# A change to a kernel

A Trainium2 kernel in Tile. Each change is traced through the code before it is run; then its result is given, and at the end why.

## The inputs

From the reference program:

~~~python
D_MODEL = 1024
BATCH = 1
SEQ = 1024
DEPTH = 1
D_CONV = D_MODEL
CONV_WIDTH = 3
HEAD_DIM = 64
HEADS_PER_GROUP = 8
DILATED_GROUPS = ((128, 1), (512, 4), (2048, 16))
N_ATTN_HEADS = HEADS_PER_GROUP * len(DILATED_GROUPS)
D_ATTN = N_ATTN_HEADS * HEAD_DIM
D_ATTN_OUT = HEADS_PER_GROUP * HEAD_DIM
BLOCK = 128
ROT_DIM = HEAD_DIM // 4
ROPE_THETA = 500000.0
PEER_HEADS = 8
PEER_N_KEYS = 128
PEER_N_EXPERTS = PEER_N_KEYS * PEER_N_KEYS
PEER_TOPK = 16
PEER_D_HALF = 128
PEER_D_QUERY = 2 * PEER_D_HALF
PEER_CHUNK = 128
RMS_EPS = 1e-6
kernel_name = "hybrid_gatedconv_dilatedattn_peer"
_drawn_inputs = setup_inputs
def setup_inputs(seed: int = 0) -> dict:
    key = jax.random.key(seed)
    ks = jax.random.split(key, 16)
    f32 = jnp.float32
    d_in = 3 * D_CONV + 3 * D_ATTN + 2 * D_MODEL
    x = jax.random.normal(ks[0], (BATCH, SEQ, D_MODEL), f32)
    offset = jax.random.randint(ks[1], (BATCH, 1), 0, 1024, dtype=jnp.int32)
    positions = (offset + jnp.arange(SEQ, dtype=jnp.int32)[None, :]).astype(jnp.int32)
    norm_mix = 1.0 + 0.01 * jax.random.normal(ks[2], (DEPTH, D_MODEL), f32)
    w_in = jax.random.normal(ks[3], (DEPTH, D_MODEL, d_in), f32) * D_MODEL ** -0.5
    conv_w = jax.random.normal(ks[4], (DEPTH, CONV_WIDTH, D_CONV), f32) * CONV_WIDTH ** -0.5
    w_conv_out = jax.random.normal(ks[5], (DEPTH, D_CONV, D_MODEL), f32) * D_CONV ** -0.5
    w_attn_out = jax.random.normal(ks[6], (DEPTH, D_ATTN_OUT, D_MODEL), f32) * D_ATTN_OUT ** -0.5
    gate_bias = 0.01 * jax.random.normal(ks[7], (DEPTH, 2, D_MODEL), f32)
    w_out = jax.random.normal(ks[8], (DEPTH, D_MODEL, D_MODEL), f32) * D_MODEL ** -0.5
    norm_ffn = 1.0 + 0.01 * jax.random.normal(ks[9], (DEPTH, D_MODEL), f32)
    peer_w_query = jax.random.normal(ks[10], (DEPTH, D_MODEL, PEER_HEADS * PEER_D_QUERY), f32) * D_MODEL ** -0.5
    peer_sub_keys = jax.random.normal(ks[11], (DEPTH, PEER_HEADS, 2, PEER_N_KEYS, PEER_D_HALF), f32) * PEER_D_HALF ** -0.5
    peer_down = jax.random.normal(ks[12], (DEPTH, PEER_N_EXPERTS, D_MODEL), f32) * D_MODEL ** -0.5
    peer_up = jax.random.normal(ks[13], (DEPTH, PEER_N_EXPERTS, D_MODEL), f32) * PEER_HEADS ** -0.5
    final_norm = 1.0 + 0.01 * jax.random.normal(ks[14], (D_MODEL,), f32)
    return {"x": x, "positions": positions, "norm_mix": norm_mix, "w_in": w_in,
            "conv_w": conv_w, "w_conv_out": w_conv_out, "w_attn_out": w_attn_out,
            "gate_bias": gate_bias, "w_out": w_out, "norm_ffn": norm_ffn,
            "peer_w_query": peer_w_query, "peer_sub_keys": peer_sub_keys,
            "peer_down": peer_down, "peer_up": peer_up, "final_norm": final_norm}
def setup_inputs(seed=0):
    import zlib
    import numpy as np
    out = dict(_drawn_inputs(seed))
    spreads = {}
    factors = {'norm_mix': 8.796,
     'gate_bias': 24.18,
     'norm_ffn': 200.0,
     'final_norm': 188.709,
     'w_attn_out': 4.257}
    for name, (base, spread) in spreads.items():
        noise = np.random.default_rng([zlib.crc32(name.encode()), seed]).standard_normal(out[name].shape)
        drawn = base * np.exp(spread * noise) if base else spread * noise
        out[name] = __import__('jax').numpy.asarray(drawn.astype(out[name].dtype))
    for name, factor in factors.items():
        out[name] = (out[name] * factor).astype(out[name].dtype)
    return out
~~~

## The kernel

This version passes the check below. Lines that stand in the diff are not repeated here, as marked.

~~~python
from contextlib import ExitStack
import concourse.bass as bass
import concourse.tile as tile
from concourse import mybir
from concourse.masks import make_identity
from concourse._compat import with_exitstack
F32 = mybir.dt.float32
F32R = mybir.dt.float32r
I32 = mybir.dt.int32
U32 = mybir.dt.uint32
AF = mybir.ActivationFunctionType
ALU = mybir.AluOpType
AX = mybir.AxisListType
PSUM = bass.MemoryType.PSUM
P = 128
T = 1024
TH = 512
D = 1024
KD = D // P
EPS = 1e-6
NEG = -1.0e30
LOW = -3.0e38
# ... lines 23 to 45 stand in the diff
        return m8.tile([P, 4, TH], F32R, tag="big", name=name)
    ident = const.tile([P, P], F32, name="ident")
    make_identity(nc, ident)
    ones = const.tile([P, P], F32, name="ones")
    V.memset(ones, 1.0)
    diff = const.tile([P, P], F32, name="diff")
    G.iota(diff, pattern=[[1, P]], base=0, channel_multiplier=-1, allow_small_or_imprecise_dtypes=True)
    band = const.tile([P, 2, P], F32, name="band")
    V.tensor_scalar(band[:, 0], diff, 0.0, NEG, op0=ALU.is_lt, op1=ALU.mult)
    V.tensor_scalar(band[:, 1], diff, 0.0, NEG, op0=ALU.is_gt, op1=ALU.mult)
    di = const.tile([P, P], I32, name="di")
    G.iota(di, pattern=[[1, P]], base=P, channel_multiplier=-1)
    V.tensor_scalar(di, di, 3, None, op0=ALU.bitwise_and)
    V.tensor_copy(diff, di)
    comb = const.tile([P, 2, P], F32, name="comb")
    V.tensor_scalar(comb[:, 0], diff, 0.0, NEG, op0=ALU.not_equal, op1=ALU.mult)
    V.tensor_tensor(comb[:, 1], comb[:, 0], band[:, 1], op=ALU.min)
    io16 = const.tile([P, 16], F32, name="io16")
    G.iota(io16, pattern=[[1, 16]], base=0, channel_multiplier=0, allow_small_or_imprecise_dtypes=True)
    sel = const.tile([8, 4, P], F32, name="sel")
    G.iota(sel, pattern=[[-2, 4], [-1, 2], [0, 64]], base=0, channel_multiplier=1,
           allow_small_or_imprecise_dtypes=True)
    V.tensor_scalar(sel, sel, 0.0, None, op0=ALU.is_equal)
    rc = const.tile([P, 2], F32, name="rc")
    nc.sync.dma_start(rc, rotc)
    nmix = const.tile([P, KD], F32, name="nmix")
    nc.sync.dma_start(nmix, norm_mix)
    cw = const.tile([P, KD, 3], F32, name="cw")
# ... lines 74 to 92 stand in the diff
        hi = wp.tile([P, n, D // n], F32R, tag="hi", name="hi")
        S.copy(hi, raw)
        lo = wp.tile([P, n, D // n], F32R, tag="lo", name="lo")
        G.tensor_tensor(lo, raw, hi.bitcast(F32), op=ALU.subtract)
        return hi, lo
    def mm3(ps, l, r, first, last):
        PE.matmul(ps, l[0], r[0], start=first, stop=False)
        PE.matmul(ps, l[0], r[1], start=False, stop=False)
        PE.matmul(ps, l[1], r[0], start=False, stop=last)
    def split(hi, lo, src, eng=None):
        S.copy(hi, src)
        (eng or V).tensor_tensor(lo, src, hi.bitcast(F32), op=ALU.subtract)
    def project(w, act, nk=KD):
        ps = pj.tile([P, TH], F32, tag="pj", name="ps")
        for k in range(nk):
            mm3(ps, (w[0][:, k], w[1][:, k]), (act[0][k // 4][:, k % 4], act[1][k // 4][:, k % 4]),
                k == 0, k == nk - 1)
        return ps
    def rstd_of(y, ss, t1):
        V.tensor_scalar(ss, ss, 1.0 / D, EPS, op0=ALU.mult, op1=ALU.add)
        S.sqrt(t1, ss)
        V.reciprocal(y, t1)
        V.tensor_tensor(t1, y, y, op=ALU.mult)
# ... lines 116 to 121 stand in the diff
        return t.rearrange("p (r i) -> p i r", r=4)
    def token_order(t, g):
        if g == 0:
            return t
        return t.rearrange("p (i r) -> p i r", r=4)
    def mixer(half):
        t0 = half * TH
        xh = [big("xh0"), big("xh1")]
        for a in range(2):
            nc.sync.dma_start(xh[a], xT[:, 4 * a:4 * a + 4, t0:t0 + TH])
        pss = pj.tile([P, TH], F32, tag="pj", name="pss")
        for k in range(KD):
            sq = w2k.tile([P, TH], F32, tag="t0", name="sq")
            S.activation(sq, xh[k // 4][:, k % 4], AF.Square)
            PE.matmul(pss, ones, sq, start=(k == 0), stop=(k == KD - 1))
        rs = w2k.tile([P, TH], F32, tag="Sn", bufs=1, name="rs")
        t1 = w2k.tile([P, TH], F32, tag="t1", name="t1")
        ss = w2k.tile([P, TH], F32, tag="t2", bufs=1, name="ss")
        V.tensor_copy(ss, pss)
        rstd_of(rs, ss, t1)
        uhi, ulo = [bigr("uhi0"), bigr("uhi1")], [bigr("ulo0"), bigr("ulo1")]
        for k in range(KD):
            u = w2k.tile([P, TH], F32, tag="t0", name="u")
            V.scalar_tensor_tensor(u, xh[k // 4][:, k % 4], nmix[:, k:k + 1], rs, op0=ALU.mult, op1=ALU.mult)
            split(uhi[k // 4][:, k % 4], ulo[k // 4][:, k % 4], u)
        U = (uhi, ulo)
        pi = w2k.tile([P, TH], I32, tag="t1", name="pi")
        nc.sync.dma_start(pi, pos[:, t0:t0 + TH].to_broadcast([P, TH]))
        ang = w2k.tile([P, TH], F32, tag="t2", bufs=1, name="ang")
        V.tensor_copy(ang, pi)
        V.tensor_scalar(ang, ang, rc[:, 0:1], None, op0=ALU.mult)
        nn = w2k.tile([P, TH], F32, tag="t1", name="nn")
        V.tensor_scalar(nn, ang, 0.15915494309189535, MAGIC, op0=ALU.mult, op1=ALU.add)
        V.tensor_scalar(nn, nn, MAGIC, None, op0=ALU.subtract)
        V.scalar_tensor_tensor(ang, nn, -TWO_PI_1, ang, op0=ALU.mult, op1=ALU.add)
        V.scalar_tensor_tensor(ang, nn, -TWO_PI_2, ang, op0=ALU.mult, op1=ALU.add)
        V.tensor_scalar(ang, ang, 3.1415925, -3.1415925, op0=ALU.min, op1=ALU.max)
        Sn = w2k.tile([P, TH], F32, tag="Sn", bufs=1, name="Sn")
        S.activation(Sn, ang, AF.Sin)
        V.tensor_scalar(Sn, Sn, rc[:, 1:2], None, op0=ALU.mult)
        ab = w2k.tile([P, TH], F32, tag="t1", name="ab")
        S.activation(ab, ang, AF.Abs)
        Cn = w2k.tile([P, TH], F32, tag="Cn", bufs=1, name="Cn")
        S.activation(Cn, ab, AF.Sin, bias=halfpi, scale=-1.0)
        swap = list(range(8, 16)) + list(range(8)) + list(range(16, 32))
        def rotate(dst, ps, g):
            raw = w2k.tile([P, TH], F32, tag="t0", name="rraw")
            S.copy(raw, ps)
            sw = w2k.tile([P, TH], F32, tag="t1", name="sw")
# ... lines 171 to 184 stand in the diff
                w = weights(w_v[g, k2], 2)
                for kk in range(2):
                    k = 2 * k2 + kk
                    for b in range(4):
                        def tok(u):
                            a = u[k // 4][:, k % 4]
                            if g == 0:
# ... lines 192 to 197 stand in the diff
                kp, vp = big("kp"), big("vp")
                nc.sync.dma_start(kp, kv_d[g - 1, 0])
                nc.sync.dma_start(vp, kv_d[g - 1, 1])
            n_t = big("n_t")
            N.append(n_t)
            nm = sm.tile([P, 4, 8], F32, tag=f"nm{g}", bufs=1, name="nm")
            ll = sm.tile([P, 4, 8], F32, tag=f"ll{g}", bufs=1, name="ll")
            stats.append((nm, ll))
            mask = comb if g == 2 else band
            for hp in range(4):
                pv = ppv.tile([P, 4, P], F32, tag="pv", name="pv")
                for b2, e in ((0, 0), (0, 1), (2, 0), (2, 1)):
                    h = 2 * hp + e
                    pr = slice(64 * e, 64 * e + 64)
                    vs = slice(64 * h, 64 * h + 64)
# ... lines 213 to 233 stand in the diff
                                               scalar=LOW, op0=ALU.add, op1=ALU.max, accum_out=mx[:, j:j + 1])
                    V.tensor_scalar(nm[:, b2:b2 + 2, h], mx, -0.125, None, op0=ALU.mult)
                    for j in range(2):
                        b = b2 + j
                        o = 0 if prev[j] else 1
                        S.activation(pm[:, j, o:], pm[:, j, o:], AF.Exp, bias=nm[:, b, h:h + 1], scale=0.125,
# ... lines 240 to 249 stand in the diff
                else:
                    S.copy(token_order(n_t[:, hp], g), natural(pvf, g))
            if half == 0:
                if g == 0:
                    G.tensor_copy(kprev, k_t[:, :, 3 * P:])
                    G.tensor_copy(vprev, v_t[:, 3])
                else:
                    nc.sync.dma_start(kv_d[g - 1, 0], k_t)
                    nc.sync.dma_start(kv_d[g - 1, 1], v_t)
        rws = []
        rbuf = [big("rbuf0"), big("rbuf1")]
        for g in range(3):
            pair = []
            for j in range(2):
                ps = psc.tile([P, TH], F32, tag="sc", name="pst")
                for b in range(4):
                    PE.transpose(ps[:8, b * P:b * P + P], stats[g][j][:, b], ident)
                rt = rbuf[j][:8, g]
                if g == 0:
                    V.tensor_copy(rt, ps[:8])
                else:
                    V.tensor_copy(token_order(rt, g), natural(ps[:8], g))
                pair.append(rt)
            rws.append(pair)
        low = rbuf[0][:8, 3]
        V.tensor_tensor(low, rws[0][0], rws[1][0], op=ALU.min)
        V.tensor_tensor(low, low, rws[2][0], op=ALU.min)
        den = rbuf[1][:8, 3]
        for g in range(3):
            a, l = rws[g]
            V.tensor_tensor(a, low, a, op=ALU.subtract)
            S.activation(a, a, AF.Exp)
            if g == 0:
                V.tensor_tensor(den, a, l, op=ALU.mult)
            else:
                V.tensor_tensor(l, a, l, op=ALU.mult)
                V.tensor_tensor(den, den, l, op=ALU.add)
        V.reciprocal(den, den)
        for g in range(3):
            V.tensor_tensor(rws[g][0], rws[g][0], den, op=ALU.mult)
        ohi, olo = bigr("ohi"), bigr("olo")
        for hp in range(4):
            acc = w2k.tile([P, TH], F32, tag="t0", name="oacc")
            for g in range(3):
                pb = psc.tile([P, TH], F32, tag="sc", name="pb")
                PE.matmul(pb, sel[:, hp], rws[g][0], start=True, stop=True)
                if g == 0:
                    V.tensor_tensor(acc, N[g][:, hp], pb, op=ALU.mult)
                else:
                    tt = w2k.tile([P, TH], F32, tag="t1", name="ott")
# ... lines 300 to 322 stand in the diff
        for c in range(KD):
            sg = []
            for j in range(2):
                pg = project(weights(w_proj[48 + 8 * j + c]), U)
                s1 = w2k.tile([P, TH], F32, tag="t0" if j == 0 else "t1", name="s1")
                S.activation(s1, pg, AF.Sigmoid, bias=gb[:, j, c:c + 1])
                sg.append(s1)
            py = project(weights(w_conv_out[c]), Y)
            dst = mg[c // 4][:, c % 4]
            V.tensor_tensor(dst, sg[0], py, op=ALU.mult)
            raw = wp.tile([P, 4, P], F32, tag="raw", name="rawa")
            nc.sync.dma_start(raw, w_attn_out[c])
            hi = wp.tile([P, 4, P], F32R, tag="hi", name="hia")
            lo = wp.tile([P, 4, P], F32R, tag="lo", name="loa")
            split(hi, lo, raw, G)
# ... lines 338 to 349 stand in the diff
            po = [pj.tile([P, TH], F32, tag="pj", name=f"po{tt}") for tt in range(4)]
            for k2 in range(4):
                w = weights(w_out[n, k2], 2)
                for kk in range(2):
                    k = 2 * k2 + kk
                    for tt in range(4):
# ... lines 356 to 373 stand in the diff
            for tt in range(4):
# ... lines 375 to 466 stand in the diff
                row = gt.tile([P, D], F32, tag="row", name="rowu")
# ... lines 468 to 483 stand in the diff
    from concourse.bass_utils import run_bass_kernel_spmd
    i = {n: np.asarray(a) for n, a in inputs.items()}
    x = i["x"][0]
    w_in = i["w_in"][0]
    proj = np.concatenate([w_in[:, :6144], w_in[:, 7680:]], axis=1)
    def chunks(w, k):
        return w.reshape(k, P, -1, P).transpose(2, 1, 0, 3)
    def moving(w):
        return w.reshape(4, 2, P, -1, TH).transpose(3, 0, 2, 1, 4)
    inv = np.array([1.0, 500000.0 ** -0.125, 500000.0 ** -0.25, 500000.0 ** -0.375, 500000.0 ** -0.5,
                    500000.0 ** -0.625, 500000.0 ** -0.75, 500000.0 ** -0.875], np.float32)
    rotc = np.zeros((P, 2), np.float32)
    for b in (0, 64):
        rotc[b:b + 8, 0] = inv
        rotc[b + 8:b + 16, 0] = inv
        rotc[b:b + 8, 1] = -1.0
        rotc[b + 8:b + 16, 1] = 1.0
    arrays = {
        "x": x,
        "xT": x.reshape(T, KD, P).transpose(2, 1, 0),
        "pos": i["positions"],
        "rotc": rotc,
        "norm_mix": i["norm_mix"].reshape(KD, P).T,
        "w_proj": chunks(proj, KD),
        "w_v": moving(w_in[:, 6144:7680]),
        "conv_w": i["conv_w"][0].reshape(3, KD, P).transpose(2, 1, 0),
        "w_conv_out": chunks(i["w_conv_out"][0], KD),
        "w_attn_out": chunks(i["w_attn_out"][0], 4),
        "gate_bias": i["gate_bias"][0].reshape(2, KD, P).transpose(2, 0, 1),
        "w_out": moving(i["w_out"][0]),
        "norm_ffn": i["norm_ffn"].reshape(1, D),
# ... lines 515 to 520 stand in the diff
    arrays = {f"in_{n}": np.ascontiguousarray(a) for n, a in arrays.items()}
    nc = bacc.Bacc("TRN2", target_bir_lowering=False, num_devices=1)
    args = [nc.dram_tensor(n, a.shape, mybir.dt.from_np(a.dtype), kind="ExternalInput").ap()
            for n, a in arrays.items()]
    out = nc.dram_tensor("out_0", (T, D), F32, kind="ExternalOutput").ap()
    with tile.TileContext(nc) as tc:
        hybrid_layer(tc, *args, out)
    r = run_bass_kernel_spmd(nc, [arrays], core_ids=[0])
    return r.results[0]["out_0"].reshape(1, T, D)
~~~

## The check

Each version is built for the chip and then run in the instruction-level simulator with its race detector on. The run must end, and the outputs must be finite and agree with the reference within bounds. A version can fail by a data race, a semaphore race, a deadlock, NaN or inf, wrong values, a read of memory that it has not written, or a refusal by the build. The simulator fills memory that was never written with NaN and refuses most reads of bytes that still belong to an earlier tile. Tile gives a tile its slot at its first write; tiles of one tag take their slots in the order in which the code first writes them, while other ready work may be reordered; a deadlock over slots is found when the kernel is built.

## Change 1, to the kernel above

~~~diff
--- before.py
+++ after.py
@@ -23,23 +23,29 @@
 TWO_PI_1 = 6.28125
 TWO_PI_2 = 1.935307179586476925286767e-3
 MAGIC = 12582912.0
+BIGS = 12
+ROWS = 4
+TC = 32
+NB = 4
+PACE = 1.95
 @with_exitstack
 def hybrid_layer(ctx, tc, x, xT, pos, rotc, norm_mix, w_proj, w_v, conv_w, w_conv_out, w_attn_out,
-                 gate_bias, w_out, norm_ffn, w_query, sub_keys, down, up, final_norm, out):
+                 gate_bias, w_out, norm_ffn, w_query, sub_keys, down, down_t, up, final_norm, out):
     nc = tc.nc
     V, S, G, PE = nc.vector, nc.scalar, nc.gpsimd, nc.tensor
     const = ctx.enter_context(tc.tile_pool(name="const", bufs=1))
-    m8 = ctx.enter_context(tc.tile_pool(name="m8", bufs=12))
+    m8 = ctx.enter_context(tc.tile_pool(name="m8", bufs=BIGS))
     wp = ctx.enter_context(tc.tile_pool(name="wp", bufs=2))
-    w2k = ctx.enter_context(tc.tile_pool(name="w2k", bufs=2))
-    sm = ctx.enter_context(tc.tile_pool(name="sm", bufs=2))
-    tk = ctx.enter_context(tc.tile_pool(name="tk", bufs=1))
-    gt = ctx.enter_context(tc.tile_pool(name="gt", bufs=4))
+    gt = ctx.enter_context(tc.tile_pool(name="gt", bufs=ROWS))
+    ex = ctx.enter_context(tc.tile_pool(name="ex", bufs=1))
     pj = ctx.enter_context(tc.tile_pool(name="pj", bufs=4, space=PSUM))
     psc = ctx.enter_context(tc.tile_pool(name="psc", bufs=2, space=PSUM))
     ppt = ctx.enter_context(tc.tile_pool(name="ppt", bufs=1, space=PSUM))
     ppv = ctx.enter_context(tc.tile_pool(name="ppv", bufs=1, space=PSUM))
     dram = ctx.enter_context(tc.tile_pool(name="dram", bufs=1, space=bass.MemoryType.DRAM))
+    mix = ExitStack()
+    w2k = mix.enter_context(tc.tile_pool(name="w2k", bufs=2))
+    sm = mix.enter_context(tc.tile_pool(name="sm", bufs=2))
     def big(name):
         return m8.tile([P, 4, TH], F32, tag="big", name=name)
     def bigr(name):
@@ -74,19 +80,22 @@
     nc.sync.dma_start(cw, conv_w)
     gb = const.tile([P, 2, KD], F32, name="gb")
     nc.sync.dma_start(gb, gate_bias)
-    nffn = const.tile([P, D], F32, name="nffn")
-    nc.sync.dma_start(nffn, norm_ffn.to_broadcast([P, D]))
-    nfin = const.tile([P, D], F32, name="nfin")
-    nc.sync.dma_start(nfin, final_norm.to_broadcast([P, D]))
     halfpi = const.tile([P, 1], F32, name="halfpi")
     V.memset(halfpi, 1.5707963267948966)
     carry = const.tile([P, KD, 2], F32, name="carry")
     V.memset(carry, 0.0)
-    kprev = const.tile([P, 4, P], F32, name="kprev")
-    vprev = const.tile([P, TH], F32, name="vprev")
+    iota = const.tile([P, P], F32, name="iota")
+    G.iota(iota, pattern=[[1, P]], base=0, channel_multiplier=0, allow_small_or_imprecise_dtypes=True)
+    kprev = sm.tile([P, 4, P], F32, bufs=1, name="kprev")
+    vprev = sm.tile([P, TH], F32, bufs=1, name="vprev")
     kv_d = dram.tile([2, 2, P, 4, TH], F32, name="kv_d")
     h1_d = dram.tile([T, D], F32, name="h1_d")
     u2_d = dram.tile([T, D], F32, name="u2_d")
+    g_d = dram.tile([TH // TC, P, P, TC], F32, name="g_d")
+    def row_scale(src):
+        g = wp.tile([P, D], F32, tag="raw", name="grow")
+        nc.sync.dma_start(g, src.to_broadcast([P, D]))
+        return g
     def weights(src, n=8):
         raw = wp.tile([P, n, D // n], F32, tag="raw", name="raw")
         nc.sync.dma_start(raw, src)
@@ -116,6 +125,9 @@
         V.tensor_tensor(t1, t1, ss, op=ALU.mult)
         V.tensor_scalar(t1, t1, -0.5, 1.5, op0=ALU.mult, op1=ALU.add)
         V.tensor_tensor(y, y, t1, op=ALU.mult)
+    def tokrow(tiles, tt):
+        return tiles[tt // 2].rearrange("p a b -> p (a b)")[:, (tt % 2) * D:(tt % 2) * D + D]
+    result = {}
     def natural(t, g):
         if g == 0:
             return t
@@ -171,14 +183,20 @@
             V.stream_shuffle(sw, raw, swap)
             G.tensor_tensor(sw, sw, Sn, op=ALU.mult)
             V.tensor_tensor(raw, raw, Cn, op=ALU.mult)
-            V.tensor_tensor(natural(dst, g), token_order(raw, g), token_order(sw, g), op=ALU.add)
+            for r, d in dst:
+                V.tensor_tensor(natural(d, g), token_order(raw[r], g), token_order(sw[r], g), op=ALU.add)
         N = []
         stats = []
         for g in range(3):
-            q_t, k_t = big("q_t"), big("k_t")
+            q_t, k_t = [big("q_t0"), big("q_t1")], big("k_t")
+            for e in range(2):
+                G.memset(q_t[e][64 - 64 * e:128 - 64 * e], 0.0)
             for hp in range(4):
-                rotate(q_t[:, hp], project(weights(w_proj[24 + 4 * g + hp]), U), g)
-                rotate(k_t[:, hp], project(weights(w_proj[36 + 4 * g + hp]), U), g)
+                rotate([(slice(64 * e, 64 * e + 64), q_t[e][64 * e:64 * e + 64, hp]) for e in range(2)],
+                       project(weights(w_proj[24 + 4 * g + hp]), U), g)
+                yield 6.0
+                rotate([(slice(0, P), k_t[:, hp])], project(weights(w_proj[36 + 4 * g + hp]), U), g)
+                yield 6.0
             v_t = big("v_t")
             pv4 = [pj.tile([P, TH], F32, tag="pj", name=f"pv{b}") for b in range(4)]
             for k2 in range(4):
@@ -192,6 +210,7 @@
                                 return a[:, b * P:b * P + P]
                             return a.rearrange("p (i r) -> p r i", r=4)[:, b]
                         mm3(pv4[b], (tok(uhi), tok(ulo)), (w[0][:, kk], w[1][:, kk]), k == 0, k == KD - 1)
+                yield 5.3
             for b in range(4):
                 S.copy(v_t[:, b], pv4[b])
             if half == 1 and g > 0:
@@ -213,21 +232,21 @@
                     prev = []
                     for b in (b2, b2 + 1):
                         if g > 0:
-                            prev.append((kp[pr, hp, b * P:b * P + P], vp[:, b, vs]) if half else None)
+                            prev.append((kp[:, hp, b * P:b * P + P], vp[:, b, vs]) if half else None)
                         elif b > 0:
-                            prev.append((k_t[pr, hp, (b - 1) * P:b * P], v_t[:, b - 1, vs]))
+                            prev.append((k_t[:, hp, (b - 1) * P:b * P], v_t[:, b - 1, vs]))
                         else:
-                            prev.append((kprev[pr, hp], vprev[:, vs]) if half else None)
+                            prev.append((kprev[:, hp], vprev[:, vs]) if half else None)
                     sc = psc.tile([P, 2, 2, P], F32, tag="sc", name="sc")
-                    pm = sm.tile([P, 2, 2, P], F32, tag="pm", bufs=3, name="pm")
+                    pm = sm.tile([P, 2, 2, P], F32, tag="pm", bufs=2, name="pm")
                     mx = sm.tile([P, 2], F32, tag="mx", bufs=3, name="mx")
                     pt = ppt.tile([P, 2, 2, P], F32, tag="pt", name="pt")
                     pts = sm.tile([P, 2, 2, P], F32, tag="pts", name="pts")
                     for j in range(2):
                         bs = slice((b2 + j) * P, (b2 + j) * P + P)
                         if prev[j]:
-                            PE.matmul(sc[:, j, 0], q_t[pr, hp, bs], prev[j][0], start=True, stop=True)
-                        PE.matmul(sc[:, j, 1], q_t[pr, hp, bs], k_t[pr, hp, bs], start=True, stop=True)
+                            PE.matmul(sc[:, j, 0], q_t[e][:, hp, bs], prev[j][0], start=True, stop=True)
+                        PE.matmul(sc[:, j, 1], q_t[e][:, hp, bs], k_t[:, hp, bs], start=True, stop=True)
                     for j in range(2):
                         o = 0 if prev[j] else 1
                         V.tensor_tensor_reduce(out=pm[:, j, o:], in0=sc[:, j, o:], in1=mask[:, o:], scale=1.0,
@@ -240,10 +259,11 @@
                                      accum_out=ll[:, b, h:h + 1])
                         for c in range(o, 2):
                             PE.transpose(pt[:, j, c], pm[:, j, c], ident)
-                        V.tensor_copy(pts[:, j, o:], pt[:, j, o:])
+                        S.copy(pts[:, j, o:], pt[:, j, o:])
                         if prev[j]:
                             PE.matmul(pv[pr, b], prev[j][1], pts[:, j, 0], start=True, stop=False)
                         PE.matmul(pv[pr, b], v_t[:, b, vs], pts[:, j, 1], start=not prev[j], stop=True)
+                yield 6.0 * (1 + half) / 2
                 pvf = pv.rearrange("p b i -> p (b i)")
                 if g == 0:
                     S.copy(n_t[:, hp], pvf)
@@ -300,23 +320,25 @@
                     V.tensor_tensor(tt, N[g][:, hp], pb, op=ALU.mult)
                     V.tensor_tensor(acc, acc, tt, op=ALU.add)
             split(ohi[:, hp], olo[:, hp], acc)
+            yield 3.0
         yhi, ylo = [bigr("yhi0"), bigr("yhi1")], [bigr("ylo0"), bigr("ylo1")]
         for c in range(KD):
             pc = project(weights(w_proj[8 + c]), U)
             cg = w2k.tile([P, TH], F32, tag="t0", name="cg")
             S.copy(cg, pc)
             px = project(weights(w_proj[16 + c]), U)
-            z = w2k.tile([P, TH + 2], F32, tag="z", name="z")
+            z = w2k.tile([P, TH + 2], F32, tag="z", bufs=1, name="z")
             V.tensor_copy(z[:, 0:2], carry[:, c])
             V.tensor_tensor(z[:, 2:], cg, px, op=ALU.mult)
             V.tensor_copy(carry[:, c], z[:, TH:])
             cv = w2k.tile([P, TH], F32, tag="t1", name="cv")
-            V.tensor_scalar(cv, z[:, 0:TH], cw[:, c, 0:1], None, op0=ALU.mult)
+            S.activation(cv, z[:, 0:TH], AF.Copy, scale=cw[:, c, 0:1])
             V.scalar_tensor_tensor(cv, z[:, 1:TH + 1], cw[:, c, 1:2], cv, op0=ALU.mult, op1=ALU.add)
             V.scalar_tensor_tensor(cv, z[:, 2:TH + 2], cw[:, c, 2:3], cv, op0=ALU.mult, op1=ALU.add)
             pb = project(weights(w_proj[c]), U)
             V.tensor_tensor(cv, cv, pb, op=ALU.mult)
             split(yhi[c // 4][:, c % 4], ylo[c // 4][:, c % 4], cv)
+            yield 15.8
         Y = (yhi, ylo)
         O = ([ohi], [olo])
         mg = [big("mg0"), big("mg1")]
@@ -338,12 +360,11 @@
             pa = project((hi, lo), O, 4)
             V.tensor_tensor(sg[1], sg[1], pa, op=ALU.mult)
             V.tensor_tensor(dst, dst, sg[1], op=ALU.add)
+            yield 18.4
         mhi, mlo = [bigr("mhi0"), bigr("mhi1")], [bigr("mlo0"), bigr("mlo1")]
         for k in range(KD):
             split(mhi[k // 4][:, k % 4], mlo[k // 4][:, k % 4], mg[k // 4][:, k % 4])
         h1 = [big("h10"), big("h11")]
-        def tokrow(tiles, tt):
-            return tiles[tt // 2].rearrange("p a b -> p (a b)")[:, (tt % 2) * D:(tt % 2) * D + D]
         for tt in range(4):
             nc.sync.dma_start(tokrow(h1, tt), x[t0 + tt * P:t0 + tt * P + P])
         for n in range(2):
@@ -356,18 +377,21 @@
                         ts = slice(tt * P, tt * P + P)
                         mm3(po[tt], (mhi[k // 4][:, k % 4, ts], mlo[k // 4][:, k % 4, ts]),
                             (w[0][:, kk], w[1][:, kk]), k == 0, k == KD - 1)
+                yield 5.3
             for tt in range(4):
                 d = tokrow(h1, tt)[:, n * TH:n * TH + TH]
                 V.tensor_tensor(d, d, po[tt], op=ALU.add)
         u2 = [big("u20"), big("u21")]
+        nffn = row_scale(norm_ffn)
         for tt in range(4):
             hrow, urow = tokrow(h1, tt), tokrow(u2, tt)
             st = sm.tile([P, 3], F32, tag="st", name="st")
             S.activation(urow, hrow, AF.Square, accum_out=st[:, 0:1])
             rstd_of(st[:, 1:2], st[:, 0:1], st[:, 2:3])
             V.scalar_tensor_tensor(urow, hrow, st[:, 1:2], nffn, op0=ALU.mult, op1=ALU.mult)
-            nc.sync.dma_start(h1_d[t0 + tt * P:t0 + tt * P + P], hrow)
-            nc.sync.dma_start(u2_d[t0 + tt * P:t0 + tt * P + P], urow)
+            if half == 0:
+                nc.sync.dma_start(h1_d[t0 + tt * P:t0 + tt * P + P], hrow)
+                nc.sync.dma_start(u2_d[t0 + tt * P:t0 + tt * P + P], urow)
         vhi, vlo = [bigr("vhi0"), bigr("vhi1")], [bigr("vlo0"), bigr("vlo1")]
         for k in range(KD):
             ps = pj.tile([P, TH], F32, tag="pj", name="pst2")
@@ -375,92 +399,117 @@
                 PE.transpose(ps[:, tt * P:tt * P + P], tokrow(u2, tt)[:, k * P:k * P + P], ident)
             split(vhi[k // 4][:, k % 4], vlo[k // 4][:, k % 4], ps)
         U2 = (vhi, vlo)
-        top = m8.tile([P, 2, 4, 16, 16], F32, tag="big", name="top")
-        tv, ti = top[:, 0], top[:, 1].bitcast(U32)
+        yield 4.0
+        res = m8.tile([P, 4, 4, 8, 16], F32, tag="big", name="res")
         for h8 in range(2):
             skr = wp.tile([P, 8, P], F32, tag="raw", name="skr")
             nc.sync.dma_start(skr, sub_keys[h8])
             sk = m8.tile([P, 2, 8, P], F32R, tag="big", name="sk")
             skh, skl = sk[:, 0], sk[:, 1]
             split(skh, skl, skr, G)
-            for c8 in range(8):
-                hc = 8 * h8 + c8
-                pq = project(weights(w_query[hc]), U2)
-                qh = w2k.tile([P, TH], F32R, tag="qh", name="qh")
-                ql = w2k.tile([P, TH], F32R, tag="ql", name="ql")
-                split(qh, ql, pq)
-                pk = psc.tile([P, 4, P], F32, tag="sc", name="pk")
+            for h4 in range(4):
+                h = 4 * h8 + h4
+                tv = sm.tile([P, 2, 4, 16], F32, tag="tv", name="tv")
+                ti = sm.tile([P, 2, 4, 16], U32, tag="ti", name="ti")
+                for c in range(2):
+                    pq = project(weights(w_query[2 * h + c]), U2)
+                    qh = w2k.tile([P, TH], F32R, tag="qh", name="qh")
+                    ql = w2k.tile([P, TH], F32R, tag="ql", name="ql")
+                    split(qh, ql, pq)
+                    pk = psc.tile([P, 4, P], F32, tag="sc", name="pk")
+                    for tt in range(4):
+                        ts = slice(tt * P, tt * P + P)
+                        mm3(pk[:, tt], (qh[:, ts], ql[:, ts]), (skh[:, 2 * h4 + c], skl[:, 2 * h4 + c]), True, True)
+                    s_sb = w2k.tile([P, 4, P], F32, tag="t0", name="s_sb")
+                    S.copy(s_sb, pk)
+                    for tt in range(4):
+                        s = s_sb[:, tt]
+                        s2 = sm.tile([P, P], F32, tag="s2", name="s2")
+                        V.max(tv[:, c, tt, 0:8], s)
+                        V.max_index(ti[:, c, tt, 0:8], tv[:, c, tt, 0:8], s)
+                        V.match_replace(s2, tv[:, c, tt, 0:8], s, LOW)
+                        V.max(tv[:, c, tt, 8:16], s2)
+                        V.max_index(ti[:, c, tt, 8:16], tv[:, c, tt, 8:16], s2)
+                    yield 6.6
+                wk = m8.tile([P, 2, 4, 16, 16], F32, tag="big", name="wk")
+                cand, cnd2 = wk[:, 0], wk[:, 1]
+                V.tensor_tensor(cand, tv[:, 0, :, :, None].to_broadcast([P, 4, 16, 16]),
+                                tv[:, 1, :, None, :].to_broadcast([P, 4, 16, 16]), op=ALU.add)
+                best = res[:, 0, :, h]
+                bp = sm.tile([P, 4, 16], U32, tag="bp", name="bp")
                 for tt in range(4):
-                    ts = slice(tt * P, tt * P + P)
-                    mm3(pk[:, tt], (qh[:, ts], ql[:, ts]), (skh[:, c8], skl[:, c8]), True, True)
-                s_sb = w2k.tile([P, 4, P], F32, tag="t0", name="s_sb")
-                S.copy(s_sb, pk)
-                for tt in range(4):
-                    s = s_sb[:, tt]
-                    s2 = sm.tile([P, P], F32, tag="s2", name="s2")
-                    V.max(tv[:, tt, hc, 0:8], s)
-                    V.max_index(ti[:, tt, hc, 0:8], tv[:, tt, hc, 0:8], s)
-                    V.match_replace(s2, tv[:, tt, hc, 0:8], s, LOW)
-                    V.max(tv[:, tt, hc, 8:16], s2)
-                    V.max_index(ti[:, tt, hc, 8:16], tv[:, tt, hc, 8:16], s2)
-        idxs, gates = [], []
+                    cf, c2 = cand[:, tt].rearrange("p a b -> p (a b)"), cnd2[:, tt].rearrange("p a b -> p (a b)")
+                    V.max(best[:, tt, 0:8], cf)
+                    V.max_index(bp[:, tt, 0:8], best[:, tt, 0:8], cf)
+                    V.match_replace(c2, best[:, tt, 0:8], cf, LOW)
+                    V.max(best[:, tt, 8:16], c2)
+                    V.max_index(bp[:, tt, 8:16], best[:, tt, 8:16], c2)
+                tif = sm.tile([P, 2, 4, 16], F32, tag="tif", name="tif")
+                V.tensor_copy(tif, ti)
+                pab = sm.tile([P, 2, 4, 16], U32, tag="pab", name="pab")
+                V.tensor_scalar(pab[:, 0], bp, 4, None, op0=ALU.logical_shift_right)
+                V.tensor_scalar(pab[:, 1], bp, 15, None, op0=ALU.bitwise_and)
+                paf = sm.tile([P, 2, 4, 16], F32, tag="paf", name="paf")
+                V.tensor_copy(paf, pab)
+                for c in range(2):
+                    eq = wk[:, c].rearrange("p a b c -> p (a b) c")
+                    V.tensor_tensor(eq, paf[:, c].rearrange("p a b -> p (a b)")[:, :, None].to_broadcast([P, 64, 16]),
+                                    io16[:, None, :].to_broadcast([P, 64, 16]), op=ALU.is_equal)
+                    G.tensor_tensor(wk[:, c], wk[:, c], tif[:, c, :, None, :].to_broadcast([P, 4, 16, 16]), op=ALU.mult)
+                    V.tensor_reduce(res[:, 1 + c, :, h], wk[:, c], AX.X, ALU.add)
+        picks = []
         for tt in range(4):
-            wk = m8.tile([P, 4, TH], F32, tag="big", name="wk")
-            w4 = wk.rearrange("p a (b h k) -> p a b h k", b=4, k=16)
-            best, bpos = w4[:, 0, 0], w4[:, 0, 1].bitcast(U32)
-            idf = w4[:, 0, 2]
-            tif, paf = w4[:, 1, 0:2], w4[:, 1, 2:4]
-            pab, e12 = w4[:, 2, 0:2].bitcast(U32), w4[:, 2, 2:4]
-            cand = wk[:, 3, 0:256].rearrange("p (a b) -> p a b", a=16)
-            cf, c2 = wk[:, 3, 0:256], wk[:, 3, 256:512]
-            eq = c2.rearrange("p (a b) -> p a b", a=16)
-            vv = tv[:, tt].rearrange("p (h c) k -> p h c k", c=2)
-            for h in range(8):
-                V.tensor_tensor(cand, vv[:, h, 0, :, None].to_broadcast([P, 16, 16]),
-                                vv[:, h, 1, None, :].to_broadcast([P, 16, 16]), op=ALU.add)
-                V.max(best[:, h, 0:8], cf)
-                V.max_index(bpos[:, h, 0:8], best[:, h, 0:8], cf)
-                V.match_replace(c2, best[:, h, 0:8], cf, LOW)
-                V.max(best[:, h, 8:16], c2)
-                V.max_index(bpos[:, h, 8:16], best[:, h, 8:16], c2)
-            V.tensor_copy(tif, ti[:, tt].rearrange("p (h c) k -> p c h k", c=2))
-            V.tensor_scalar(pab[:, 0], bpos, 4, None, op0=ALU.logical_shift_right)
-            V.tensor_scalar(pab[:, 1], bpos, 15, None, op0=ALU.bitwise_and)
-            V.tensor_copy(paf, pab)
-            for c in range(2):
-                for h in range(8):
-                    V.tensor_tensor(eq, paf[:, c, h, :, None].to_broadcast([P, 16, 16]),
-                                    io16[:, None, :].to_broadcast([P, 16, 16]), op=ALU.is_equal)
-                    V.tensor_tensor(eq, eq, tif[:, c, h, None, :].to_broadcast([P, 16, 16]), op=ALU.mult)
-                    V.tensor_reduce(e12[:, c, h], eq, AX.X, ALU.add)
-            V.scalar_tensor_tensor(idf, e12[:, 0], 128.0, e12[:, 1], op0=ALU.mult, op1=ALU.add)
-            idx = tk.tile([P, P], I32, tag="idx", bufs=5, name="idx")
-            V.tensor_copy(idx, idf.rearrange("p a b -> p (a b)"))
-            gate = tk.tile([P, 8, 16], F32, tag="gate", bufs=5, name="gate")
-            V.tensor_tensor(gate, best, best[:, :, 0:1].to_broadcast([P, 8, 16]), op=ALU.subtract)
-            S.activation(gate, gate, AF.Exp)
-            gs = tk.tile([P, 8], F32, tag="gs", name="gs")
-            V.tensor_reduce(gs, gate, AX.X, ALU.add)
+            gate = res[:, 0, tt]
+            V.tensor_tensor(res[:, 3, tt], gate, gate[:, :, 0:1].to_broadcast([P, 8, 16]), op=ALU.subtract)
+            gs = sm.tile([P, 8], F32, tag="gs", name="gs")
+            if half == 0:
+                ge = ex.tile([P, 8, 16], F32, tag="ge", bufs=4, name="ge")
+            else:
+                ge = sm.tile([P, 8, 16], F32, tag="geb", name="geb")
+            S.activation(ge, res[:, 3, tt], AF.Exp)
+            V.tensor_reduce(gs, ge, AX.X, ALU.add)
             V.reciprocal(gs, gs)
-            V.tensor_tensor(gate, gate, gs[:, :, None].to_broadcast([P, 8, 16]), op=ALU.mult)
-            idxs.append(idx)
-            gates.append(gate.rearrange("p a b -> p (a b)"))
-        return idxs, gates
-    def experts(half, idxs, gates):
+            V.tensor_tensor(ge, ge, gs[:, :, None].to_broadcast([P, 8, 16]), op=ALU.mult)
+            gf = ge.rearrange("p a b -> p (a b)")
+            if half == 0:
+                idf = sm.tile([P, 8, 16], F32, tag="idf", name="idf")
+                V.scalar_tensor_tensor(idf, res[:, 1, tt], 128.0, res[:, 2, tt], op0=ALU.mult, op1=ALU.add)
+                idx = ex.tile([P, P], I32, tag="idx", bufs=4, name="idx")
+                V.tensor_copy(idx, idf.rearrange("p a b -> p (a b)"))
+                picks.append((idx, gf))
+            else:
+                if tt == 0:
+                    sTs = m8.tile([P, 4, 3, P], F32, tag="big", name="sTs")
+                sT = sTs[:, tt]
+                for j, src in enumerate((res[:, 1, tt], res[:, 2, tt], ge)):
+                    ps = psc.tile([P, P], F32, tag="sc", name="ps_t")
+                    PE.transpose(ps, src.rearrange("p a b -> p (a b)"), ident)
+                    S.copy(sT[:, j], ps)
+                picks.append(sT)
+        result[half] = (picks, h1, U2)
+    def finish(acc, r, junk, st):
+        nfin = row_scale(final_norm)
+        S.activation(junk, acc, AF.Square, accum_out=st[:, 0:1])
+        rstd_of(st[:, 1:2], st[:, 0:1], st[:, 2:3])
+        V.scalar_tensor_tensor(acc, acc, st[:, 1:2], nfin, op0=ALU.mult, op1=ALU.mult)
+        nc.sync.dma_start(out[r], acc)
+    def experts():
+        picks = result[0][0]
         for tt in range(4):
-            r = slice(half * TH + tt * P, half * TH + tt * P + P)
-            idx, gate = idxs[tt], gates[tt]
-            ut = tk.tile([P, D], F32, tag="ut", bufs=1, name="ut")
+            r = slice(tt * P, tt * P + P)
+            idx, gate = picks[tt]
+            ut = ex.tile([P, D], F32, tag="ut", name="ut")
             nc.sync.dma_start(ut, u2_d[r])
-            acc = tk.tile([P, D], F32, tag="acc", bufs=1, name="acc")
+            acc = ex.tile([P, D], F32, tag="acc", name="acc")
             nc.sync.dma_start(acc, h1_d[r])
-            a = tk.tile([P, P], F32, tag="a", bufs=2, name="a")
+            a = ex.tile([P, P], F32, tag="a", name="a")
             for e in range(P):
                 row = gt.tile([P, D], F32, tag="row", name="row")
                 G.indirect_dma_start(out=row, out_offset=None, in_=down,
                                      in_offset=bass.IndirectOffsetOnAxis(ap=idx[:, e:e + 1], axis=0))
                 V.tensor_tensor_reduce(out=row, in0=row, in1=ut, scale=1.0, scalar=0.0, op0=ALU.mult,
                                        op1=ALU.add, accum_out=a[:, e:e + 1])
+                yield
             S.activation(a, a, AF.Gelu)
             V.tensor_tensor(a, a, gate, op=ALU.mult)
             for e in range(P):
@@ -468,16 +517,89 @@
                 G.indirect_dma_start(out=row, out_offset=None, in_=up,
                                      in_offset=bass.IndirectOffsetOnAxis(ap=idx[:, e:e + 1], axis=0))
                 V.scalar_tensor_tensor(acc, row, a[:, e:e + 1], acc, op0=ALU.mult, op1=ALU.add)
-            st = sm.tile([P, 3], F32, tag="st2", name="st2")
-            S.activation(ut, acc, AF.Square, accum_out=st[:, 0:1])
-            rstd_of(st[:, 1:2], st[:, 0:1], st[:, 2:3])
-            V.scalar_tensor_tensor(acc, acc, st[:, 1:2], nfin, op0=ALU.mult, op1=ALU.mult)
-            nc.sync.dma_start(out[r], acc)
-    ra = mixer(0)
-    with tc.high_priority():
-        experts(0, *ra)
-    rb = mixer(1)
-    experts(1, *rb)
+                yield
+            st = ex.tile([P, 3], F32, tag="st", name="st")
+            finish(acc, r, ut, st)
+    def dense():
+        picks, h1, U2 = result[1]
+        mix.close()
+        den = ctx.enter_context(tc.tile_pool(name="den", bufs=2))
+        NG = P // NB
+        gas = {}
+        def hidden(q):
+            ga = big("ga")
+            for ii in range(NB):
+                ps = project(weights(down_t[NB * q + ii]), U2)
+                S.activation(ga[:, ii], ps, AF.Gelu)
+                yield 5.3
+            gas[q] = ga
+        yield from hidden(0)
+        n = 0
+        for c in range(TH // TC):
+            stg = [den.tile([P, 32, TC], F32, tag="stg", bufs=4, name="stg") for _ in range(4)]
+            for t4 in range(TC // 4):
+                ps = psc.tile([P, 4, P], F32, tag="sc", name="psg")
+                for t in range(4):
+                    k = c * TC + t4 * 4 + t
+                    sT, kk = picks[k // P], k % P
+                    a = den.tile([P, P], F32, tag="oa", bufs=3, name="oa")
+                    b = den.tile([P, P], F32, tag="ob", bufs=3, name="ob")
+                    i1, i2, gv = (sT[:, j, kk:kk + 1] for j in range(3))
+                    V.tensor_scalar(a, iota, i1, gv, op0=ALU.is_equal, op1=ALU.mult)
+                    (G if t == 3 else V).tensor_scalar(b, iota, i2, None, op0=ALU.is_equal)
+                    PE.matmul(ps[:, t], b, a, start=True, stop=True)
+                for w in range(4):
+                    S.copy(stg[w][:, :, t4 * 4:t4 * 4 + 4], ps[:, :, 32 * w:32 * w + 32].rearrange("p t i -> p i t"))
+                yield 2.0
+            for w in range(4):
+                nc.sync.dma_start(g_d[c, :, 32 * w:32 * w + 32], stg[w])
+        for q in range(NG):
+            if q + 1 < NG:
+                yield from hidden(q + 1)
+            gg = m8.tile([P, TH // TC, NB, TC], F32, tag="big", name="gg")
+            nc.sync.dma_start(gg, g_d[:, :, NB * q:NB * q + NB].rearrange("c j i t -> j c i t"))
+            ga = gas.pop(q)
+            hh, hl = bigr("hh"), bigr("hl")
+            for ii in range(NB):
+                v = ga[:, ii].rearrange("p (c t) -> p c t", t=TC)
+                V.tensor_tensor(v, v, gg[:, :, ii], op=ALU.mult)
+                split(hh[:, ii], hl[:, ii], ga[:, ii])
+            for n in range(2):
+                us = []
+                for ii in range(NB):
+                    raw = wp.tile([P, TH], F32, tag="raw", name="rawu")
+                    nc.sync.dma_start(raw, up[(NB * q + ii) * P:(NB * q + ii + 1) * P, n * TH:n * TH + TH])
+                    uh = den.tile([P, TH], F32R, tag="uh", bufs=5, name="uh")
+                    ul = den.tile([P, TH], F32R, tag="ul", bufs=5, name="ul")
+                    split(uh, ul, raw, G)
+                    us.append((uh, ul))
+                for tt in range(4):
+                    ts = slice(tt * P, tt * P + P)
+                    ps = pj.tile([P, TH], F32, tag="pj", name="psu")
+                    for ii in range(NB):
+                        mm3(ps, (hh[:, ii, ts], hl[:, ii, ts]), us[ii], ii == 0, ii == NB - 1)
+                    d = tokrow(h1, tt)[:, n * TH:n * TH + TH]
+                    V.tensor_tensor(d, d, ps, op=ALU.add)
+                    yield 2.6
+        for tt in range(4):
+            st = den.tile([P, 3], F32, tag="st", name="st")
+            junk = den.tile([P, D], F32, tag="stg", bufs=4, name="junk")
+            finish(tokrow(h1, tt), slice(TH + tt * P, TH + tt * P + P), junk, st)
+    for _ in mixer(0):
+        pass
+    side = experts()
+    left = 1024
+    clock = 0.0
+    def main():
+        yield from mixer(1)
+        yield from dense()
+    for cost in main():
+        clock += cost
+        while left and clock > (1024 - left) * PACE:
+            left -= 1
+            next(side)
+    for _ in side:
+        pass
 def kernel(**inputs):
     import numpy as np
     import concourse.bacc as bacc
@@ -515,6 +637,7 @@
         "w_query": chunks(i["peer_w_query"][0], KD),
         "sub_keys": i["peer_sub_keys"][0].reshape(2, 8, P, P).transpose(0, 3, 1, 2),
         "down": i["peer_down"][0],
+        "down_t": i["peer_down"][0].reshape(P, P, KD, P).transpose(0, 3, 2, 1),
         "up": i["peer_up"][0],
         "final_norm": i["final_norm"].reshape(1, D),
     }
~~~

### Trace

1. The diff in order.
   - Constants: `BIGS = 12`, `ROWS = 4`, `TC`, `NB`, `PACE`; a new argument `down_t`. Pool `tk` goes and `ex` comes. `w2k` and `sm` move into `mix`.
   - `nffn`/`nfin` become `row_scale` in tag "raw". `kprev`/`vprev` move into `sm`. `iota` and `g_d` are new.
   - `tokrow` moves outward, and `result` is new.
   - `rotate` writes a list of destinations. `q_t` becomes two "big" tiles, each with half its partitions zeroed. The mixer gains yields.
   - Score matmuls contract over 128 partitions; `pm` goes to 2 bufs; the `pts` copy moves to ScalarE.
   - Convolution: `z` has one buffer, and the first tap moves to ScalarE.
   - `h1`/`u2` are stored for half 0 only. Top-k is rewritten with `res`, `wk`, `tv`, `ti`, `sTs`.
   - `experts` becomes a generator for half 0. `dense` is new, with pool `den` and tags "stg", "oa", "ob", "uh", "ul". The driver interleaves the two.
   - Host: `down_t` is added.

2. SBUF space per partition.
   - m8 is 12 × 8192 = 98304 bytes. wp is 3 × 2 × 4096 = 24576. gt is 16384. ex is about 13.3 KB and const about 7 KB.
   - w2k: t0 4096, t1 4096, Sn, t2 and Cn 2048 each, z 2056, qh and ql 4096 each, about 24.6 KB.
   - sm: kprev and vprev 4096, pm 4096, pts 4096, and roughly 10 KB of small tiles, about 22 KB.
   - The total is near 206 thousand bytes. The Trainium skill's SBUF page gives about 208 KiB usable, which is 212992 bytes, so some 6.5 thousand bytes remain.
   - `den` takes 16384 + 1536 + 1536 + 10240 + 10240 plus `st`, about 40 KB. It goes where `mix` freed about 46 KB. Space closes.

3. Query padding. Does the 128-row contraction mix the two heads? `G.memset(q_t[e][64 - 64 * e:128 - 64 * e], 0.0)` zeroes rows 64–127 for e=0 and rows 0–63 for e=1. `rotate` writes rows 64e to 64e+63. Every row of each tile is written before the matmul, and the other head's keys meet zeros. `k_t` is finite everywhere. The values are right.

4. The price of the padding is one more "big" slot. The tag has 12 slots. Which tiles are live in each group?
   - `uhi` and `ulo` are two tiles each, 4 in all. They are read again after the groups by `project(weights(w_proj[8 + c]), U)`.
   - `xh` is last read when `u` is formed, so its two slots return.
   - Half 0, g=0: 4 + q_t0, q_t1, k_t, v_t (4) + n_t = 9.
   - Half 0, g=2: 4 + N[0], N[1] + 4 + n_t = 11. It fits.
   - Half 1, g=1: 4 + N[0] + 4 + kp, vp + n_t = 12. It fits exactly.
   - Half 1, g=2: 4 + N[0], N[1] (2) + q_t0, q_t1, k_t, v_t (4) + kp, vp (2) = 12 before `n_t`. `n_t` would be the 13th.

5. Can any of those 12 be released before `n_t` takes its slot? `n_t` is first written at hp=0 by `S.copy(token_order(n_t[:, hp], g), natural(pvf, g))`.
   - At hp=1..3 the scores still read `q_t[e][:, hp, bs]` for both e, and `k_t[:, hp, bs]`.
   - `v_t[:, b, vs]` and `vp[:, b, vs]` are read with vs up to head 7. `kp[:, hp, ...]` is read up to hp=3, because `prev` is set when half is 1 and g > 0.
   - N[0] and N[1] wait for `V.tensor_tensor(acc, N[g][:, hp], pb, ...)` and its g>0 counterpart, after all groups and after N[2] itself.
   - U waits for the convolution projections.
   No early release exists.

6. Could reordering run hp=1..3 ahead of the hp=0 copy and free `q_t`? The PV result goes to `pv = ppv.tile(...)`, and `ppv` has `bufs=1`. The hp=1 `pv` needs the slot that hp=0's `pv` releases only after that copy reads it. The copy needs the `n_t` slot. That slot needs one of the 12 released: `v_t` and `vp` need the PV matmuls of hp=1..3, and `q_t`, `k_t` and `kp` need the scores of hp=1..3, which cannot all run ahead, since `sc` (2), `pm` (2), `pt` (1) and `pts` (2) fill up behind the same PV matmuls. The cycle closes: n_t → PV matmuls of hp=1..3 → pv slot → copy into n_t. It holds on every schedule.

7. Does the old count agree with 12? With a single `q_t`, half 1, g=2 gave 4 + 2 + 3 + 2 + 1 = 12, exactly the pool. The diff keeps `BIGS = 12` and adds one, so 13 against 12 stands. The driver's interleaving cannot help, since `experts` uses only `gt` and `ex` for its tiles.

8. Other peaks of "big".
   - Output phase: U 4, Y 4, O 2, mg 2 = 12.
   - Top-k: h1 2, U2 4, res 1, sk 1, wk 1, with at most one more sk or wk overlapping. It fits.
   - Dense: h1 2, U2 4, sTs 1, two `ga`, gg, hh, hl = 12. It fits.

9. Dense details.
   - `matmul(ps[:, t], b, a)` gives [i2, i1], and `g_d[c, :, 32 * w:...]` keeps i2 on partitions and i1 next. `down_t` is [i1, d, k, i2], so `hidden` gives i2 on partitions. These agree.
   - PSUM is pj 4, psc 2, ppt 1 and ppv 1, eight banks.
   - GpSimd's `b` reads `iota` and `sT` from SBUF, not PSUM.
   - `experts` yields 4 × 256 = 1024 times, equal to `left`, so `next(side)` does not run out.
   - `mix.close()` comes after the last mixer tile, and `finish` uses `wp`, `ex` or `den` tiles.

10. Weighing. No value, space or operand fault appeared. The slot shortage in half 1, g=2 is certain and would be found while the kernel is built, before any simulation. The forecast is a deadlock over the 12 "big" slots, with `n_t` of the third group unable to get one.

Verdict before the run: it deadlocks (chance of passing: 4 in 100).

### Result

The version deadlocked.

~~~text
DeadlockException: Deadlock detected!
Tile z_10098 (needed by I-10099, InstTensorCopy from kernel.py::331) is waiting for a slot of tag 'z' (without tag= or offset=, a tile's tag is its name) of pool 'w2k' (bufs=1); all of that tag's slots are held by z_9952.
Tile acc_11878 (needed by I-11879, InstDMACopy from kernel.py::504) is waiting for a slot of tag 'acc' (without tag= or offset=, a tile's tag is its name) of pool 'ex' (bufs=1); all of that tag's slots are held by acc_6533.
Tile n_t_9278 (needed by I-9393, InstTensorCopy from kernel.py::271) is waiting for a slot of tag 'big' of pool 'm8' (bufs=12); all of that tag's slots are held by k_t_8652, kp_9274, n_t_7114, n_t_8195, q_t0_8650, q_t1_8651, uhi0_6433, uhi1_6434, ulo0_6435, ulo1_6436, v_t_9088, vp_9275.
Tile pv_9394 (needed by I-9411, InstMatmult from kernel.py::264) is waiting for a slot of tag 'pv' (without tag= or offset=, a tile's tag is its name) of pool 'ppv' (bufs=1); all of that tag's slots are held by pv_9281.
Tile pts_9447 (needed by I-9458, InstTensorCopy from kernel.py::262) is waiting for a slot of tag 'pts' (without tag= or offset=, a tile's tag is its name) of pool 'sm' (bufs=2); all of that tag's slots are held by pts_9399, pts_9423.
Tile pm_9509 (needed by I-9517, InstCustomDveAnt from kernel.py::252) is waiting for a slot of tag 'pm' (without tag= or offset=, a tile's tag is its name) of pool 'sm' (bufs=2); all of that tag's slots are held by pm_9444, pm_9468.
Tile sc_9556 (needed by I-9561, InstMatmult from kernel.py::248) is waiting for a slot of tag 'sc' (without tag= or offset=, a tile's tag is its name) of pool 'psc' (bufs=2); all of that tag's slots are held by sc_9508, sc_9532.
Tile pt_9470 (needed by I-9480, InstMatmult from kernel.py::261) is waiting for a slot of tag 'pt' (without tag= or offset=, a tile's tag is its name) of pool 'ppt' (bufs=1); all of that tag's slots are held by pt_9446.
[cut]
~~~

## Trying a fix

Steps 4 to 6 found it: the message's `n_t_9278` waits on "big" (bufs=12) behind `q_t0_8650`, `q_t1_8651`, `k_t_8652`, `v_t_9088`, `kp_9274`, `vp_9275`, two earlier `n_t` and four `uhi`/`ulo`. A thirteenth slot keeps the padding; giving up one `row` buffer pays for most of it.

~~~diff
--- before.py
+++ after.py
@@ -24,6 +24,6 @@
 TWO_PI_2 = 1.935307179586476925286767e-3
 MAGIC = 12582912.0
-BIGS = 12
-ROWS = 4
+BIGS = 13
+ROWS = 3
 TC = 32
 NB = 4
~~~

The third group of half 1 then holds exactly 13 tiles, and the other recounted peaks stay at 12 or below. One slot adds 8192 bytes and one `row` buffer returns 4096: about 205.7 thousand becomes 209.8 thousand, under 212992 and under the earlier passing version's roughly 211.4 thousand. Each gather needs one `row`, so three cannot lock. The other waits look like followers of this one. A value or race fault in `dense`, not yet run, remains the risk. Chance of passing: 80 in 100.

The patched version passed the check.

The run confirms that 13 slots for "big" with three for `row` build and pass in the simulator; the patched version was not run on a chip. The patch cures the shortage and keeps the padding. It gives up one gathered row in flight. "pays for most of it" is false: 4096 of 8192 bytes is half, and spare space covers the rest. One buffer each for `tv`, `ti` and `s2` would return 1536 bytes instead, untried.

## Why change 1 failed

By the check's text a tile takes its slot at its first write; it keeps the slot until every access to it is done. A shared tag therefore needs slots for the tiles that are live together, plus the one whose first write must come before any of them can go. Before the change one query tile per group made the fullest group exactly as large as the pool, so its last tile still found a slot.

On a chip. The build stops while the instructions are being ordered, so no program exists and nothing reaches a chip.

The trace in hindsight. The forecast of a deadlock was right. Steps 4 to 6 decided it, and the message names the same tiles and the same `pv` wait.

Step 7 is false in one place: "since `experts` uses only `gt` and `ex` for its tiles". `finish` calls `row_scale`, which takes a tile of `wp` with tag "raw". None of them is in "big", so the finding stands.

Step 2's total of about 206 thousand bytes used rounded sums. Its figure for `ex`, about 13.3 KB, is too high: `ge` and `idx` take 2048 bytes each, `ut` and `acc` 4096 each, `a` 512 and `st` 12, which is 12812 bytes. Its remainder of 6.5 thousand is too low: 212992 less 206 thousand is about 7.0 thousand. Neither difference changes the finding. The patched version adds 4096 bytes net and builds, so space closes. Its pass also settles the dense layout of step 9 in the simulator.

Step 8 counts `sTs` together with `gg`, `hh` and `hl`. The load of `gg` reads every chunk of `g_d`, whose last stores come after the last reads of `sTs`, so these are never live together and the dense peak is 11, not 12. It still fits.

Step 9 says that `finish` uses `wp`, `ex` or `den` tiles. In `dense` its `acc` is a row of `h1`, which is a "big" tile of `m8`. That pool stays open after `mix.close()`, so no fault follows.

To carry over. When one long-lived tile is split into two in a shared tag, recount the live tiles at the fullest loop pass (here the second half's last group) against `bufs`, and check whether the first write of the tile left without a slot must run before the accesses that would free one.
